# Bidirectional state-space scan and gated MLP with adaptive normalisation and output projection

A Trainium2 kernel in Tile, and a series of changes to it. Each change is traced through the code, then its result is given.

The kernel normalises and modulates the input, projects it with matmuls on `hi`/`lo` F32R pairs, and runs eight groups of a two-direction state-space scan before the gate and output stages; the last steps of the scan run during the first latent block. In the scan part, each pass over `REST` streams the weights of one tile through `half`, accumulates in a PSUM tile and calls `plan_tile`. That call puts the steps of the tile on a list with planned times, and `pump` emits the due steps in time order between matmuls. A tile with 512 columns advances the clock by 8 × 1.3 = 10.4 and a latent one by 8 × 0.65 = 5.2, so the planned times fix the code order on every engine. Semaphores come from Tile, and tiles that share a tag follow one another through its slots.

## The inputs

The reference program's inputs, by name, type and shape:

~~~text
x: float32 [1, 256, 2048]
c: float32 [1, 2048]
ctx: float32 [1, 256, 2048]
c_ctx: float32 [2048]
w_ada: float32 [1, 2048, 6144]
b_ada: float32 [1, 6144]
g_pre: float32 [1, 2048]
g_post: float32 [1, 2048]
w_in: float32 [1, 2048, 12352]
conv_w: float32 [1, 5, 4096]
conv_b: float32 [1, 4096]
dt_bias: float32 [1, 2, 32]
a_log: float32 [1, 2, 32]
d_skip: float32 [1, 32]
g_ssd: float32 [1, 2048]
g_v: float32 [1, 2048]
w_s: float32 [1, 16, 128, 128]
b_s: float32 [1, 16, 128]
g_mlp: float32 [1, 2048]
w_out: float32 [1, 4096, 2048]
~~~

## The kernel

This version passes the check below. Parts that the changes do not touch are left out, as marked.

~~~python
from contextlib import ExitStack
import concourse.bass as bass
import concourse.tile as tile
from concourse import mybir
from concourse.masks import make_identity
from concourse._compat import with_exitstack
F32 = mybir.dt.float32
F32R = mybir.dt.float32r
BF16 = mybir.dt.bfloat16
AF = mybir.ActivationFunctionType
ALU = mybir.AluOpType
PSUM = bass.MemoryType.PSUM
P = 128
D = 2048
KT = D // P
TOK = 512
EPS = 1e-6
NGRP = 8
FIRST = (0, 1, 2, 3, 12, 13, 15)
REST = tuple(i for i in range(32) if i not in FIRST)
NST = len(FIRST)
WST = 64 + NST * P
WH = 64 + 3 * P
NSING = 4
LAST = (-1, 4, 5, 0, 1, 2, 3, 6)
WSSD = (0, 1, 2, 3, 4, 12, 5, 6, 13, 7, 8, 14, 9, 10, 15, 11)
C_BADA, C_GPRE, C_GSSD, C_GMLP, C_BS, C_CW, C_CB, NPC = 0, 48, 64, 80, 96, 112, 272, 304
def _tile_order():
    order = []
    for g in range(NGRP):
        order += [2 * g, 2 * g + 1, 16 + g, 24 + g]
    return order
# ... lines 33 to 52 left out
):
    nc = tc.nc
    ORDER = _tile_order()
    def mkpool(**kw):
        return tc.tile_pool(reuse_waits="tile", **kw)
# ... lines 58 to 60 left out
    def load_raw(src, name):
        raw = wp["raw"].tile([P, 2048], F32, tag="raw", name=name)
        nc.sync.dma_start(raw, src)
        return raw
    def split(raw, n, name):
        hi = wp["spl"].tile([P, n], F32R, tag="hi", name=f"hi_{name}")
        lo = wp["spl"].tile([P, n], F32R, tag="lo", name=f"lo_{name}")
        nc.scalar.copy(hi, raw)
        nc.vector.tensor_tensor(lo, raw, hi.bitcast(F32), op=ALU.subtract)
        return hi, lo
    ypad = ctx.enter_context(mkpool(name="ypad", bufs=1, side="right"))
    ypad.tile([P, 120], F32, name="ypad")
    ypool = ctx.enter_context(mkpool(name="ypool", bufs=1, side="right"))
    y = ypool.tile([P, 2, D], F32, tag="big16", name="y")
# ... lines 75 to 81 left out
    pc = cpool.tile([P, NPC], F32, name="pc")
    nc.scalar.dma_start(pc, pcols)
    dtc = stp.tile([P, 64], F32, name="dtc")
    ident = cpool.tile([P, P], F32, name="ident")
    make_identity(nc, ident)
    ones = cpool.tile([P, P], F32, name="ones")
    nc.vector.memset(ones, 1.0)
    def tri(pool, name, sgn, strict):
        t = pool.tile([P, P], F32, name=name)
        nc.gpsimd.memset(t, 1.0)
        nc.gpsimd.affine_select(
            out=t, in_=t, pattern=[[sgn, P]], compare_op=ALU.is_gt if strict else ALU.is_ge,
            fill=0.0, base=0, channel_multiplier=-sgn,
        )
        return t
# ... lines 97 to 100 left out
    dsk = cpool.tile([P, 32], F32, name="dsk")
    hb = stp.tile([P, KT, 2], F32, name="hb")
    ha = stp.tile([P, KT, 2], F32, name="ha")
    bsc1 = stp.tile([P, KT], F32, name="bsc1")
    nc.vector.scalar_tensor_tensor(bsc1, pc[:, C_BADA + 16 : C_BADA + 32], 1.0, pc[:, C_GPRE : C_GPRE + 16],
                                   op0=ALU.add, op1=ALU.mult)
    gate = cpool.tile([P, 48], F32, name="gate")
    nc.gpsimd.memset(gate, 0.0)
    cpool.tile([P, 64], F32, name="cpad")
    hhi = [hpool.tile([P, TOK], F32R, name=f"hhi{k}") for k in range(KT)]
    hlo = [hpool.tile([P, TOK], F32R, name=f"hlo{k}") for k in range(KT)]
    def mm3(ps, whi, wlo, k, start, stop, lat_only=False):
        s = slice(256, 512) if lat_only else slice(0, 512)
        nc.tensor.matmul(ps, lhsT=whi, rhs=hhi[k][:, s], start=start, stop=False)
        nc.tensor.matmul(ps, lhsT=whi, rhs=hlo[k][:, s], start=False, stop=False)
        nc.tensor.matmul(ps, lhsT=wlo, rhs=hhi[k][:, s], start=False, stop=stop)
    def bc(ap, axis, n):
        u = ap.unsqueeze(axis)
        shp = list(u.shape)
        shp[axis] = n
        return u.to_broadcast(shp)
    def yseg(j):
        return y[:, j // 4, (j % 4) * 512 : (j % 4 + 1) * 512]
# ... lines 124 to 131 left out
    A = yseg(7)[:, 320:384]
# ... lines 133 to 135 left out
    def spt(shape, name):
        return sps.tile(shape, F32, tag="s", name=name)
    xT = stx.tile([P, KT, TOK], F32, name="xT")
    epsc = stp.tile([P, 1], F32, name="epsc")
    nc.vector.memset(epsc, EPS)
    sc = stp.tile([P, KT, 32], F32, name="sc")
    nc.vector.memset(sc, 0.0)
    sc2 = stp.tile([P, KT, 2], F32, name="sc2")
    nc.sync.dma_start(sc2, ccols)
    sel = stp.tile([P, 4, 32], F32, name="sel")
# ... lines 146 to 148 left out
    UNITS = [(kt,) for kt in range(NSING)] + [(m, m + 1) for m in range(NSING, KT, 2)]
    def ada_place(ci):
        if ci < 2 * NSING:
            return ci // 2, 64, 8 * (ci % 2), 8
        return (ci - 2 * NSING) // 4 + NSING, 128, 4 * (ci % 4), 4
    def ada_load(*cs):
        for ci in cs:
            ada_raw[ci] = load_raw(wada[ci], f"ada_{ci}")
    ada_ps = {}
    def ada_rows(c):
        u, k0 = c // 2, 8 * (c % 2)
        if k0 == 0:
            ada_ps[u] = spt([P, 512], f"psada{u}")
        ps = ada_ps[u]
        raw = ada_raw.pop(c)
        for kk in range(8):
            g = kk % 4
            nc.tensor.matmul(ps[32 * g : 32 * g + 32, 0:256], lhsT=sc[:, k0 + kk, :], rhs=raw[:, kk * 256 : (kk + 1) * 256],
                             start=k0 == 0 and kk < 4, stop=k0 > 0 and kk >= 4)
    def ada_keep(u):
        cp = st2.tile([P, 256], F32, tag="cp", name=f"adac{u}")
        nc.vector.tensor_copy(cp, ada_ps[u][:, 0:256])
        ada_ps[u] = cp, ada_ps[u][:, 256:260]
    def ada_sum(u):
        cp, pt = ada_ps[u]
        for q in range(2):
            nc.tensor.matmul(pt[:, 2 * q : 2 * q + 2], lhsT=cp[:, q * P : (q + 1) * P], rhs=sel[:, 0, 0:2],
                             start=True, stop=True)
    def ada_one(u):
        pt = ada_ps.pop(u)[1]
        nc.scalar.activation(ha[:, u, :], pt[:, 0:2], AF.Identity, bias=bsc1[:, u : u + 1],
                             scale=pc[:, C_GPRE + u : C_GPRE + u + 1])
        nc.scalar.activation(hb[:, u, :], pt[:, 2:4], AF.Identity, bias=pc[:, C_BADA + u : C_BADA + u + 1])
    def ada_mm(ci):
        u, n, k0, nk = ada_place(ci)
        if k0 == 0:
            ada_ps[u] = spt([P, 512], f"psada{u}")
        ps = ada_ps[u]
        raw = ada_raw.pop(ci)
        for kk in range(nk):
            k = k0 + kk
            for g in range(4):
                o = (kk * 4 + g) * n
                nc.tensor.matmul(ps[32 * g : 32 * g + 32, 0:n], lhsT=sc[:, k, :], rhs=raw[:, o : o + n],
                                 start=k == 0, stop=k == KT - 1)
    def ada_fin(u):
        ps = ada_ps.pop(u)
        n = 64 * len(UNITS[u])
        ada_ps[u] = tr = st2.tile([P, 128], F32, tag="row", name=f"adat{u}")
        nc.vector.transpose(tr[:, 0:n], ps[:, 0:n])
        ada_ab(u, 0)
    def ada_ab(u, q):
        kt, tr = UNITS[u][q], ada_ps[u]
        nc.scalar.activation(ha[:, kt, :], tr[:, 64 * q : 64 * q + 2], AF.Identity, bias=bsc1[:, kt : kt + 1],
                             scale=pc[:, C_GPRE + kt : C_GPRE + kt + 1])
        nc.scalar.activation(hb[:, kt, :], tr[:, 64 * q + 32 : 64 * q + 34], AF.Identity,
                             bias=pc[:, C_BADA + kt : C_BADA + kt + 1])
    ET = mybir.EngineType
# ... lines 207 to 209 left out
    def wst_load(kt):
        w = st3.tile([P, WST], F32, tag="wst", name=f"wst{kt}")
        nc.sync.dma_start(w, wst[kt])
        wraw[kt] = w
# ... lines 214 to 216 left out
    def ada_load2(c):
        ada_raw[c] = raw = wp["raw"].tile([P, 2048], F32, tag="raw", name=f"ada_{c}")
        for hf in range(2):
            nc.sync.dma_start(raw[:, hf * 1024 : (hf + 1) * 1024], wada[c][:, hf * 1024 : (hf + 1) * 1024])
    ada_load2(1)
    wraw[0] = st3.tile([P, WST], F32, tag="wst", name="wst0")
# ... lines 223 to 231 left out
    def warm(*ns):
        for n in ns:
            nc.tensor.matmul(psw[:, 0:n], lhsT=ones, rhs=ones[:, 0:1].to_broadcast([P, n]), start=True, stop=True)
# ... lines 235 to 253 left out
    rc = stp.tile([P, KT], F32, name="rc")
# ... lines 255 to 263 left out
    for i in range(6):
        psx.append(spt([P, 512], f"psx{i}") if i < 4 else acp.tile([P, 512], F32, tag="acc", name=f"psx{i}"))
# ... lines 266 to 268 left out
    def split_hi(kt, a=0, b=WST):
        if a == 0:
            sp0[kt] = (wp["spl"].tile([P, WST + 64], F32R, tag="hi", name=f"hi_st{kt}"),
                       wp["spl"].tile([P, WST - 64], F32R, tag="lo", name=f"lo_st{kt}"))
        nc.scalar.copy(sp0[kt][0][:, 64 + a : 64 + b], wraw[kt][:, a:b])
    def split_dt(kt):
        hi = sp0[kt][0]
        nc.vector.tensor_tensor(hi[:, 0:64], wraw[kt][:, 0:64], hi[:, 64:P].bitcast(F32), op=ALU.subtract)
    def split_lo(kt, a=64, b=WST):
        hi, lo = sp0[kt]
        nc.vector.tensor_tensor(lo[:, a - 64 : b - 64], wraw[kt][:, a:b], hi[:, 64 + a : 64 + b].bitcast(F32), op=ALU.subtract)
    def make_h(kt):
        sl = (slice(256, 512), slice(0, 256))
        for v, s in enumerate(sl):
            nc.vector.scalar_tensor_tensor(xT[:, kt, s], xT[:, kt, s], ha[:, kt, v : v + 1], rb[:, s],
                                           op0=ALU.mult, op1=ALU.mult)
        for v, s in enumerate(sl):
            nc.scalar.activation(hhi[kt][:, s], xT[:, kt, s], AF.Identity, bias=hb[:, kt, v : v + 1])
        for v, s in enumerate(sl):
            nc.vector.scalar_tensor_tensor(hlo[kt][:, s], xT[:, kt, s], hb[:, kt, v : v + 1],
                                           hhi[kt][:, s].bitcast(F32), op0=ALU.add, op1=ALU.subtract)
    def dt_tok():
        nc.scalar.copy(zdt, psdt)
        ps = spt([P, 4, 64], "pstok")
        for t in range(4):
            nc.tensor.matmul(ps[:, slot[t], :], lhsT=zdt[:, t * P : (t + 1) * P], rhs=fold, start=True, stop=True)
        nc.vector.tensor_tensor(zt.rearrange("p (t h) -> p t h", t=4), ps, bc(dtc, 1, 4), op=ALU.add)
# ... lines 296 to 323 left out
    STEPS = {"a": ada_mm, "f": ada_fin, "f2": lambda u: ada_ab(u, 1), "r": ada_rows, "k": ada_keep, "g": ada_sum, "o": ada_one,
             "h": make_h, "c": split_hi, "d": split_dt, "l": split_lo,
             "l1": lambda n: split_lo(n, 64, WH), "l2": lambda n: split_lo(n, WH)}
    def dt_mm(kt, low):
        nc.tensor.matmul(psdt, lhsT=sp0[kt][0][:, 0:P], rhs=(hhi, hlo)[low][kt], start=kt == 0 and not low,
                         stop=kt == KT - 1 and bool(low))
# ... lines 330 to 377 left out
    cv3 = cvs.enter_context(mkpool(name="cv3", bufs=3))
    stream = [wxbc[i] for i in range(len(REST))] + [wlat[i] for i in range(64)]
    stream += [wout[16 + j] for j in range(16)] + [wout[j] for j in WSSD]
    hold = {2 * (len(stream) - 16 + n) + hf: 4 * (j - 12) + 2 * hf
            for n, j in enumerate(WSSD) if j >= 12 for hf in range(2)}
    raws, halves = {}, {}
    pos = [0, 0]
    def load_to(n):
        while pos[0] < min(n, len(stream)):
            raws[pos[0]] = load_raw(stream[pos[0]], f"w{pos[0]}")
            pos[0] += 1
    def raw_half(u):
        load_to(u // 2 + 3)
        return raws[u // 2][:, (u % 2) * 1024 : (u % 2 + 1) * 1024]
    def split_hi(u):
        raw = raw_half(u)
        hi = wp["spl"].tile([P, 1024], F32R, tag="hi", name=f"hi_w{u}")
        nc.scalar.copy(hi, raw)
        halves[u] = (hi, None)
    def split_lo(u):
        hi = halves[u][0]
        lo = wp["spl"].tile([P, 1024], F32R, tag="lo", name=f"lo_w{u}")
        nc.vector.tensor_tensor(lo, raw_half(u), hi.bitcast(F32), op=ALU.subtract)
        halves[u] = (hi, lo)
    def split_to(n):
        while pos[1] < min(n, 2 * len(stream)):
            u = pos[1]
            raw = raw_half(u)
            if u in hold:
                for q in range(2):
                    rq, t = raw[:, q * 512 : (q + 1) * 512], hold[u] + q
                    nc.scalar.copy(hhi[t], rq)
                    nc.vector.tensor_tensor(hlo[t], rq, hhi[t].bitcast(F32), op=ALU.subtract)
            else:
                halves[u] = split(raw, 1024, f"w{u}")
            pos[1] += 1
    def half(u):
        if pos[1]:
            split_to(u + 4)
        else:
            later(0.1, lambda: split_hi(u + 3))
            later(1.4, lambda: split_lo(u + 3))
        return halves.pop(u)
    queue = []
    now = [0.0]
    seq = [0]
    def later(dt, fn):
        queue.append((now[0] + dt, seq[0], fn))
        seq[0] += 1
    def pump(dt=0.0, flush=False):
        now[0] += dt
        while True:
            due = [q for q in queue if flush or q[0] <= now[0]]
            if not due:
                return
            q = min(due)
            queue.remove(q)
            q[2]()
    done = {}
    def conv_tile(i, src, d0, ds):
        ch = ORDER[i]
# ... lines 439 to 442 left out
        T = {}
        def tap0():
            if ch < 16:
                o = cv3.tile([P, n], F32, tag="xs", name=f"xbc{i}")
            else:
                o = cv2.tile([P, n], F32, tag="cs" if lat else "bs", name=f"xbc{i}")
            nc.scalar.activation(o, src, AF.Identity, bias=pc[:, C_CB + i : C_CB + i + 1], scale=cw[:, 2:3])
            T["o"] = o
        def taps():
# ... lines 452 to 454 left out
            for k in (0, 1, 3, 4):
                s = k - 2
                parts = [(o4, src4, 64)]
                if not lat:
                    parts.append((o[:, 0:256], src[:, 0:256], 256))
                for (a, z, w) in parts:
                    o0, o1 = max(0, -s), w - max(0, s)
                    ao = a[..., o0:o1]
                    zi = z[..., o0 + s : o1 + s]
                    nc.vector.scalar_tensor_tensor(ao, zi, cw[:, k : k + 1], ao, op0=ALU.mult, op1=ALU.add)
        def silu():
            nc.scalar.activation(T["o"], T["o"], AF.Silu)
            done[i] = T["o"]
        later(d0, tap0)
        later(d0 + 0.9, taps)
        later(d0 + ds, silu)
    dtt = cv1.tile([P, 4, 64], F32, name="dtt")
    ed = cv1.tile([P, 384], F32, name="ed")
    acol = yseg(7)[:, 384:512].rearrange("p (a h) -> p a h", a=4)
    arow = yseg(6)[0:32].rearrange("p (a q) -> p a q", a=4)
    acs = drp.tile([32, 4 * P], F32, name="acs")
    eu = ed.rearrange("p (u h) -> p u h", h=32)
    def wctx(t, d):
        return eu[:, 4 + t if d == 0 else t]
    def wlt(d):
        return eu[:, 3 - d]
    eac = ed[:, 192:320].rearrange("p (c d h) -> p c d h", c=2, d=2)
    eat = ed[:, 320:384].rearrange("p (d h) -> p d h", d=2)
    def dt_all():
        nc.scalar.activation(A, A, AF.Exp)
# ... lines 485 to 488 left out
        split_hi(1)
        nc.vector.tensor_scalar(s1, e, 2.0, None, op0=ALU.add)
        nc.vector.reciprocal(s1, s1)
        split_hi(2)
        nc.vector.tensor_tensor(s1, s1, e, op=ALU.mult)
        nc.vector.tensor_tensor(s2, s1, s1, op=ALU.mult)
        nc.vector.tensor_scalar(pl, s2, 2.0 / 15.0, None, op0=ALU.mult)
        split_lo(1)
        for m in (13, 11, 9, 7, 5, 3):
            nc.vector.scalar_tensor_tensor(pl, pl, 2.0 / m, s2, op0=ALU.add, op1=ALU.mult)
        nc.vector.scalar_tensor_tensor(pl, pl, 2.0, s1, op0=ALU.add, op1=ALU.mult)
        nc.vector.scalar_tensor_tensor(dtt.rearrange("p t h -> p (t h)"), zt, 0.0, pl, op0=ALU.max, op1=ALU.add)
        nc.vector.scalar_tensor_tensor(at, dtt, -1.0, bc(A, 1, 4), op0=ALU.mult, op1=ALU.mult)
        split_lo(2)
    def dt_decay():
# ... lines 504 to 506 left out
        terms = [
            (tri_lt, slice(0, 3), slice(3, 8, 2)),
            (tri_gt, slice(3, 6), slice(0, 5, 2)),
            (ones, slice(1, 5, 3), slice(3, 5)),
            (tri_le, slice(6, 9, 2), slice(0, 7, 6)),
            (tri_ge, slice(7, 10, 2), slice(1, 8, 6)),
            (ones, slice(10, 12), slice(0, 8, 7)),
        ]
        for n, (m, dst, src) in enumerate(terms):
            nc.tensor.matmul(pu[:, dst, :], lhsT=m, rhs=a8[:, src, :], start=n == 0, stop=n == len(terms) - 1)
        nc.scalar.activation(ed, psd, AF.Exp)
    def dt_weights():
        d8 = dtt.rearrange("p t (d h) -> p (t d) h", d=2)
        nc.vector.tensor_tensor(eu[:, 0:3], eu[:, 0:3], d8[:, 3:8:2], op=ALU.mult)
        nc.vector.tensor_tensor(eu[:, 3:6], eu[:, 3:6], d8[:, 0:5:2], op=ALU.mult)
    def dt_rows():
        psa = spt([32, 4, P], "psa")
        for d in range(2):
            for c in range(2):
                nc.tensor.matmul(psa[:, d * 2 + c, :], lhsT=at[:, 3 * c, d * 32 : (d + 1) * 32],
                                 rhs=tri_le if d == 0 else tri_ge, start=True, stop=True)
        nc.scalar.copy(arow, psa)
    def dt_out():
        nc.gpsimd.dma_start(acs, arow.rearrange("h a q -> h (a q)"))
        row_load(0)
    def dt_cols():
        pst = spt([P, 4, 32], "pst")
        for a in range(4):
            nc.tensor.transpose(pst[:, a, :], arow[:, a, :], ident[0:32, 0:32])
        nc.scalar.mul(acol, pst, -1.0)
    rows_ = {}
    def row_load(g):
        if g >= NGRP:
            return
        R = cv1.tile([P, 4, 2, 2, P], F32, tag="R", name=f"R{g}")
        nc.gpsimd.dma_start(R.rearrange("p h d c q -> p (h d c q)"),
                            acs[4 * g : 4 * g + 4, :].rearrange("h x -> (h x)").unsqueeze(0).partition_broadcast(P))
        rows_[g] = R
    gs_ = {}
    def hp(ap):
        return ap.rearrange("p (h q) -> p h q", h=4)
    def ssd_x(g, xi):
        S = gs_.setdefault(g, {})
        if xi == 0:
            S["xk"] = cv2.tile([P, 4, 256], F32, tag="xk", name=f"xk{g}")
        xk = S["xk"]
        xt = done.pop(4 * g + xi)
        p = spt([P, 4, P], f"ptx{g}{xi}")
        for t in range(4):
            nc.tensor.transpose(p[:, t, :], xt[:, t * P : (t + 1) * P], ident)
        S["ptx", xi] = p
    def ssd_xc(g, xi):
        nc.scalar.copy(gs_[g]["xk"][:, :, xi * P : (xi + 1) * P], gs_[g]["ptx", xi])
    def ssd_w(g, n):
        S = gs_[g]
        if n == 0:
            S["xw"] = [cv1.tile([P, 2, 2, 256], F32R, tag=f"xw{v}", name=f"xw{v}{g}") for v in range(2)]
        if n == 2:
            S["xl"] = [cv1.tile([P, 2, 256], F32R, tag=f"yo{v}", name=f"xl{v}{g}") for v in range(2)]
        xk, h4 = S["xk"], slice(4 * g, 4 * g + 4)
        S["xf"] = xf = cv1.tile([P, 2, 256], F32, tag="xf", name=f"xf{g}{n}")
        for d in range(2):
            nc.gpsimd.tensor_tensor(hp(xf[:, d, :]), hp(xk[:, 2 + d if n == 2 else n, :]),
                                    bc((wlt(d) if n == 2 else wctx(n, d))[:, h4], 2, 64), op=ALU.mult)
    def ssd_ws(g, n):
        S = gs_[g]
        hi, lo = S["xl"] if n == 2 else [v[:, n] for v in S["xw"]]
        nc.scalar.copy(hi, S["xf"])
        nc.vector.tensor_tensor(lo, S["xf"], hi.bitcast(F32), op=ALU.subtract)
    def ssd_b(g):
        bt = done[4 * g + 2]
        bk = [cv1.tile([P, 4, P], F32R, tag=f"bk{v}", name=f"bk{v}{g}") for v in range(2)]
        p = spt([P, 4, P], f"ptb{g}")
        for t in range(4):
            nc.tensor.transpose(p[:, t, :], bt[:, t * P : (t + 1) * P], ident)
        S = gs_.setdefault(g, {})
        S["bk"], S["ptb"] = bk, p
    def ssd_bc(g):
        hi, lo = gs_[g]["bk"]
        nc.scalar.copy(hi, gs_[g]["ptb"])
        nc.vector.tensor_tensor(lo, gs_[g]["ptb"], hi.bitcast(F32), op=ALU.subtract)
    def ssd_d(g, c, h2):
        R = rows_[g]
        for h in (h2, h2 + 1):
            for d in range(2):
                nc.scalar.activation(R[:, h, d, c, :], R[:, h, d, c, :], AF.Identity,
                                     bias=acol[:, 2 * d + c, 4 * g + h : 4 * g + h + 1])
    def ssd_min(g, c):
        R = rows_[g]
        if c == 0:
            gs_.setdefault(g, {})["E"] = cv1.tile([P, 2, 4, P], F32, tag="E", name=f"E{g}")
        nc.vector.tensor_tensor(gs_[g]["E"][:, c], R[:, :, 0, c, :], R[:, :, 1, c, :], op=ALU.min)
        if c == 1:
            row_load(g + 1)
    def ssd_e(g):
        E = gs_[g]["E"]
        nc.scalar.activation(E, E, AF.Exp)
    def plan_d(d0, g, step):
        if g < NGRP:
            for n in range(4):
                later(d0 + n * step, lambda n=n: ssd_d(g, n // 2, 2 * (n % 2)))
    def plan_e(d0, g):
        if g < NGRP:
            later(d0, lambda: ssd_min(g, 0))
            later(d0 + 0.7, lambda: ssd_min(g, 1))
            later(d0 + 2, lambda: ssd_e(g))
    def ssd_cb(g):
        S = gs_[g]
        bt, ct = done[4 * g + 2], done[4 * g + 3]
        pcb = spt([P, 2, P], f"pcb{g}")
        for c in range(2):
            nc.tensor.matmul(pcb[:, c, :], lhsT=bt[:, 256 + c * P : 384 + c * P], rhs=ct[:, c * P : (c + 1) * P],
                             start=True, stop=True)
        S["pcb"] = pcb
    def ssd_cbm(g):
        S = gs_[g]
        cbf = cv1.tile([P, 2, P], F32, tag="cbf", name=f"cbf{g}")
        cbb = cv1.tile([P, 2, P], F32, tag="cbb", name=f"cbb{g}")
        nc.vector.tensor_tensor(cbb, S["pcb"], bc(tri_ge, 1, 2), op=ALU.mult)
        nc.vector.tensor_tensor(cbf, S["pcb"], bc(tri_le, 1, 2), op=ALU.mult)
        S["cbf"], S["cbb"] = cbf, cbb
    def ssd_states(g):
        S = gs_[g]
        bk, xw, xl = S["bk"], S["xw"], S["xl"]
        psc = spt([P, 2, 256], f"psc{g}")
        parts = ((0, 0), (0, 1), (1, 0))
        for t in range(2):
            for n, (a, b) in enumerate(parts):
                nc.tensor.matmul(psc, lhsT=bk[a][:, t, :], rhs=xw[b][:, t], start=t + n == 0, stop=t == 1 and n == 2)
        psl = spt([P, 2, 256], f"psl{g}")
        for d in range(2):
            for n, (a, b) in enumerate(parts):
                nc.tensor.matmul(psl[:, d, :], lhsT=bk[a][:, 2 + d, :], rhs=xl[b][:, d, :], start=n == 0, stop=n == 2)
        S["psc"], S["psl"] = psc, psl
    def ssd_hc(g):
        S = gs_[g]
        S["hs"] = cv1.tile([P, 2, 2, 256], F32, tag="xw1", name=f"hs{g}")
        nc.scalar.copy(S["hs"].rearrange("p c d x -> p (c d) x")[:, 0:4:3, :], S["psc"])
    def ssd_hd(g):
        hs, h4 = gs_[g]["hs"], slice(4 * g, 4 * g + 4)
        for d in range(2):
            c = 1 - d
            nc.gpsimd.tensor_tensor(hp(hs[:, c, d, :]), hp(hs[:, 1 - c, d, :]), bc(eat[:, d, h4], 2, 64), op=ALU.mult)
    def ssd_hl(g):
        S = gs_[g]
        for d in range(2):
            hd = S["hs"][:, 1 - d, d, :]
            nc.vector.tensor_tensor(hd, S["psl"][:, d, :], hd, op=ALU.add)
    def ssd_mb(g, c):
        S = gs_[g]
        M = cv1.tile([P, 4, P], F32, tag="M", name=f"M{g}{c}")
        nc.gpsimd.tensor_tensor(M, bc(S["cbb"][:, c, :], 1, 4),
                                bc(dtt[:, 3 * c, 32 + 4 * g : 36 + 4 * g], 2, P), op=ALU.mult)
        S["M"] = M
    def ssd_m(g, c):
        S = gs_[g]
        E, M = S["E"], S["M"]
        for h in range(4):
            nc.vector.scalar_tensor_tensor(M[:, h, :], S["cbf"][:, c, :], dtt[:, 3 * c, 4 * g + h : 4 * g + h + 1],
                                           M[:, h, :], op0=ALU.mult, op1=ALU.add)
        nc.vector.tensor_tensor(E[:, c], M, E[:, c], op=ALU.mult)
    def yg(g, c):
        return y[:, c, g * 256 : (g + 1) * 256]
    def ssd_sk(g):
        for c in range(2):
            nc.gpsimd.tensor_tensor(hp(yg(g, c)), hp(gs_[g]["xk"][:, 2 + c, :]), bc(dsk[:, 4 * g : 4 * g + 4], 2, 64),
                                    op=ALU.mult)
    def ssd_o(g):
        S = gs_[g]
        ct, hs = done[4 * g + 3], S["hs"]
        S["pso"] = [spt([P, 2, 256], f"pso{g}{c}") for c in range(2)]
        for c in range(2):
            nc.tensor.matmul(S["pso"][c], lhsT=ct[:, c * P : (c + 1) * P], rhs=hs[:, c], start=True, stop=True)
    def ssd_yo(g, c):
        S = gs_[g]
        h4 = slice(4 * g, 4 * g + 4)
        yo = cv1.tile([P, 2, 256], F32, tag=f"yo{c}", name=f"yo{g}{c}")
        nc.vector.tensor_tensor(yo.rearrange("p d (h q) -> p d h q", h=4),
                                S["pso"][c].rearrange("p d (h q) -> p d h q", h=4),
                                bc(eac[:, c, :, h4], 3, 64), op=ALU.mult)
        S["yo", c] = yo
    def ssd_ya(g, c):
        yo = gs_[g]["yo", c]
        for d in range(2):
            nc.gpsimd.tensor_tensor(yg(g, c), yg(g, c), yo[:, d, :], op=ALU.add)
    def ssd_yd(g):
        S = gs_[g]
        E, xk = S["E"], S["xk"]
        ps = spt([P, 2, 2, P], f"psy{g}")
        for c in range(2):
            for q in range(2):
                for hh in range(2):
                    h = 2 * q + hh
                    nc.tensor.matmul(ps[64 * hh : 64 * hh + 64, c, q, :], lhsT=xk[:, 2 + c, h * 64 : (h + 1) * 64],
                                     rhs=E[:, c, h, :], start=True, stop=True)
        S["psy"] = ps
    def ssd_yc(g):
        S = gs_[g]
        S["yc"] = cv1.tile([P, 2, 2, P], F32, tag="M", name=f"yc{g}")
        nc.scalar.copy(S["yc"], S["psy"])
    def ssd_yt(g):
        S = gs_[g]
        S["pty"] = spt([P, 2, 2, P], f"pty{g}")
        for c in range(2):
            for q in range(2):
                nc.tensor.transpose(S["pty"][:, c, q, :], S["yc"][:, c, q, :], ident)
    def ssd_yf(g):
        ya = y[:, :, g * 256 : (g + 1) * 256]
        nc.vector.tensor_tensor(ya, ya, gs_[g]["pty"].rearrange("p c q k -> p c (q k)"), op=ALU.add)
    def plan_tile(i, src, d0=0.0, ds=5.2, tx=7.0, tw=1.5, late=0.0, td=0.0):
        g, r = divmod(i, 4)
        conv_tile(i, src, d0, ds)
        if r < 2:
            later(d0 + tx, lambda: ssd_x(g, r))
            later(d0 + tx + 0.7, lambda: ssd_xc(g, r))
        if r == 1:
            for n in range(3):
                later(d0 + tx + tw + 2.7 * n, lambda n=n: ssd_w(g, n))
                later(d0 + tx + tw + 2.7 * n + 1.3, lambda n=n: ssd_ws(g, n))
            later(d0 + tx + tw + 7.5, lambda: ssd_sk(g))
        if r == 2:
            later(d0 + tx, lambda: ssd_b(g))
            later(d0 + tx + 0.7, lambda: ssd_bc(g))
        if r == 3:
            d0 += late
            for t, fn in [(6, ssd_cb), (6, ssd_states), (6.9, ssd_cbm), (7.6, lambda g: ssd_mb(g, 0)), (8, ssd_hc),
                          (8.7, ssd_hd), (9.4, ssd_hl), (9.5, lambda g: ssd_m(g, 0)), (11.2, lambda g: ssd_mb(g, 1)),
                          (12, ssd_o), (12.2, lambda g: ssd_m(g, 1)), (13.9, lambda g: ssd_yo(g, 0)),
                          (14.5, lambda g: ssd_yo(g, 1)), (14.7, lambda g: ssd_ya(g, 0)), (15.3, lambda g: ssd_ya(g, 1)),
                          (16 + td, ssd_yd), (16.9 + td, ssd_yc),
                          (18.6 + td, ssd_yt), (19.3 + td, ssd_yf)]:
                later(d0 + t, lambda fn=fn: fn(g))
            plan_d(d0 + 11, g + 1, 1.5)
            plan_e(d0 + 17, g + 1)
    dt_all()
    later(7.5, dt_rows)
    later(8, dt_decay)
    later(8.1, dt_out)
    later(9, dt_weights)
    later(9.2, dt_cols)
    later(2.5, lambda: nc.scalar.copy(zq[2], psx[6]))
    plan_tile(0, psx[0], 5, ds=7.5, tx=9.5)
    plan_tile(1, psx[1], 12.5, ds=8.5, tx=12.3)
    plan_tile(2, psx[2], 23.5, ds=7.5, tx=11.5)
    plan_tile(3, psx[3], 29, ds=5, late=2)
    plan_d(17, 0, 1.3)
    plan_e(22.5, 0)
    plan_tile(12, zq[0], 70, ds=7, tx=9)
    plan_tile(13, zq[1], 80, ds=7, tx=12.5)
    for n, i in enumerate(REST):
        lat = ORDER[i] >= 24
        ps = acp.tile([P, 256 if lat else 512], F32, tag="acc", name=f"psx{i}")
        for hf in range(2):
            whi, wlo = half(2 * n + hf)
            for kk in range(8):
                k = 8 * hf + kk
                w = slice(kk * P, (kk + 1) * P)
                mm3(ps, whi[:, w], wlo[:, w], k, k == 0, k == KT - 1, lat)
                if kk % 2:
                    pump(0.65 if lat else 1.3)
        if i < 8:
            plan_tile(i, ps, ds=7, tx=11.5 if i == 4 else 9, tw=17 if i == 5 else 12, late=12)
        else:
            plan_tile(i, ps, td=1.3 if i < 12 else 0, tw=6 if i == 17 else 1.5)
        if i == 14:
            plan_tile(15, zq[2], 8, late=10)
    ssq = cpool.tile([P, 3, 2, 4], F32, name="ssq")
    rr = cpool.tile([P, 3, 2], F32, name="rr")
    def rms(i):
        nc.vector.tensor_reduce(rr[:, i, :], ssq[:, i], axis=mybir.AxisListType.X, op=ALU.add)
        nc.vector.tensor_scalar(rr[:, i, :], rr[:, i, :], 1.0 / D, EPS, op0=ALU.mult, op1=ALU.add)
        nc.scalar.activation(rr[:, i, :], rr[:, i, :], AF.Sqrt)
        nc.vector.reciprocal(rr[:, i, :], rr[:, i, :])
    lt = ExitStack()
    gs = ExitStack()
    L_ = {}
    def open_lat():
        cvs.close()
        L_["big"] = ctx.enter_context(mkpool(name="big", bufs=2, side="right"))
        L_["lt2"] = lt.enter_context(mkpool(name="lt2", bufs=2))
        gsp = gs.enter_context(mkpool(name="gsp", bufs=1))
        L_["vt"] = L_["big"].tile([P, 2, D], F32, tag="b16", name="vt")
        L_["cb2"] = gsp.tile([P, D], F32, name="cb2")
        L_["junk2"] = gsp.tile([P, D], BF16, name="junk2")
        nc.gpsimd.dma_start(L_["cb2"], crow.partition_broadcast(P))
        nc.scalar.activation(L_["cb2"], L_["cb2"], AF.Silu)
    def gate_tile(j):
        raw = load_raw(wada[2 * KT + j], f"gate{j}")
        nc.vector.scalar_tensor_tensor(L_["junk2"], raw, 1.0, L_["cb2"], op0=ALU.mult, op1=ALU.mult,
                                       accum_out=gate[:, j : j + 1])
    def gate_bcast():
        gs.close()
        gp = ctx.enter_context(mkpool(name="gp", bufs=1, side="right"))
        G = gp.tile([P, D], F32, name="G")
        L_["G"] = G
        nc.gpsimd.dma_start(G, gpost.partition_broadcast(P))
        nc.vector.tensor_tensor(gate[:, 0:16], gate[:, 0:16], pc[:, C_BADA + 32 : C_BADA + 48], op=ALU.add)
        nc.vector.tensor_copy(gate[:, 32:48], gate[:, 0:16])
        gh = gp.tile([48, P], F32R, name="gh")
        gl = gp.tile([48, P], F32R, name="gl")
        g1 = gp.tile([48, P], F32R, name="g1")
        gd = gp.tile([48, 4, P], F32R, name="gd")
        gk = gp.tile([48, KT], F32, name="gk")
        nc.scalar.copy(g1, ones[0:48])
        nc.vector.tensor_tensor(gk, ident[0:48, 0:16], ident[0:48, 32:48], op=ALU.add)
        def rows():
            ps = spt([48, P], "psgt")
            nc.tensor.matmul(ps, lhsT=gate, rhs=ident, start=True, stop=True)
            nc.scalar.copy(gh, ps)
            nc.vector.tensor_tensor(gl, ps, gh.bitcast(F32), op=ALU.subtract)
            nc.vector.tensor_copy(gh[32:48], gl[32:48].bitcast(F32))
        def expand(j):
            nc.vector.tensor_tensor(gd, bc(gh.bitcast(F32), 1, 4), bc(gk[:, 4 * j : 4 * j + 4], 2, P), op=ALU.mult)
        def spread(j):
            p = spt([P, 512], f"pg{j}")
            nc.tensor.matmul(p, lhsT=g1, rhs=gd, start=True, stop=True)
            gb = G[:, j * 512 : (j + 1) * 512]
            nc.vector.tensor_tensor(gb, p, gb, op=ALU.mult)
            if j < 3:
                expand(j + 1)
# ... lines 827 to 830 left out
    def trans_split(src, j4, pair, gcol, dst_hi, dst_lo, nm):
# ... lines 832 to 836 left out
        for jj in range(2):
# ... lines 838 to 840 left out
            nc.vector.scalar_tensor_tensor(dst_lo(j), p[:, jj, :], gc, dst_hi(j).bitcast(F32),
                                           op0=ALU.mult, op1=ALU.subtract)
    def lat_v(j4, pa):
        cols = slice(j4 * 512, (j4 + 1) * 512)
        for tk in range(2):
            nc.scalar.copy(L_["vt"][:, tk, cols], pa[tk])
            sqj = L_["lt2"].tile([P, 512], BF16, tag="sqj", name=f"sqv{j4}{tk}")
            nc.scalar.activation(sqj, pa[tk], AF.Square, accum_out=ssq[:, 0, tk, j4 : j4 + 1])
        if j4 == 3:
            rms(0)
    def lat_vn(j4):
        cols = slice(j4 * 512, (j4 + 1) * 512)
        gvb = L_["lt2"].tile([P, 512], F32, tag="gvb", name=f"gvb{j4}")
        nc.gpsimd.dma_start(gvb, gv[:, cols].partition_broadcast(P))
        ws = L_["lt2"].tile([P, 4, P], F32, tag="ws", name=f"ws{j4}")
        nc.gpsimd.dma_start(ws, wsp[:, 4 * j4 : 4 * j4 + 4, :])
        for tk in range(2):
            vb = L_["vt"][:, tk, cols]
            nc.vector.scalar_tensor_tensor(vb, vb, rr[:, 0, tk : tk + 1], gvb, op0=ALU.mult, op1=ALU.mult)
        L_["ws"] = ws
    def lat_sg(j4):
        ws = L_["ws"]
        L_["sg"] = []
        for tk in range(2):
            p = spt([P, 512], f"psg{j4}{tk}")
            for gi in range(4):
                g = 4 * j4 + gi
                nc.tensor.matmul(p[:, gi * P : (gi + 1) * P], lhsT=ws[:, gi, :],
                                 rhs=L_["vt"][:, tk, g * P : (g + 1) * P], start=True, stop=True)
            L_["sg"].append(p)
    def lat_u(j4, pa):
        for tk in range(2):
            ub = L_["lt2"].tile([P, 512], F32, tag="uz", name=f"ub{j4}{tk}")
            nc.scalar.copy(ub, pa[tk])
            p = L_["sg"][tk]
            for gi in range(4):
                g = 4 * j4 + gi
                s = slice(gi * P, (gi + 1) * P)
                nc.vector.scalar_tensor_tensor(L_["vt"][:, tk, g * P : (g + 1) * P], p[:, s],
                                               pc[:, C_BS + g : C_BS + g + 1], ub[:, s], op0=ALU.add, op1=ALU.mult)
    def lat_z(kind, j4, pa):
        src = L_["vt"] if kind == 2 else y
        cols = slice(j4 * 512, (j4 + 1) * 512)
        if kind == 3 and j4 == 0:
            L_["yah"] = L_["big"].tile([P, KT, 256], F32R, tag="b16", name="yah")
            L_["yal"] = L_["big"].tile([P, KT, 256], F32R, tag="b16", name="yal")
        for tk in range(2):
            sz = L_["lt2"].tile([P, 512], F32, tag="uz", name=f"sz{kind}{j4}{tk}")
# ... lines 889 to 891 left out
            sqj = L_["lt2"].tile([P, 512], BF16, tag="sqj", name=f"sq{kind}{j4}{tk}")
# ... lines 893 to 895 left out
    def lat_t(kind, j4, pair):
        if kind == 2:
            trans_split(L_["vt"], j4, pair, C_GMLP, lambda j: hhi[j][:, 0:256], lambda j: hlo[j][:, 0:256], "m")
        else:
            yah, yal = L_["yah"], L_["yal"]
            trans_split(y, j4, pair, C_GSSD, lambda j: yah[:, j, :], lambda j: yal[:, j, :], "a")
    base = 2 * len(REST)
    for blk in range(16):
        kind, j4 = divmod(blk, 4)
        if blk == 0:
            pa = [acp.tile([P, 512], F32, tag="acc", name="pa00"), spt([P, 512], "pa01")]
        elif blk % 2 == 0:
            pa = [acp.tile([P, 512], F32, tag="acc", name=f"pa{blk}{tk}") for tk in range(2)]
# ... lines 909 to 913 left out
        for u in range(8):
            whi, wlo = half(base + blk * 8 + u)
            for kk in range(2):
                k = 2 * u + kk
                w = slice(kk * 512, (kk + 1) * 512)
                for tk in range(2):
                    t = slice(256 + tk * P, 256 + (tk + 1) * P)
                    nc.tensor.matmul(pa[tk], lhsT=hhi[k][:, t], rhs=whi[:, w], start=k == 0, stop=False)
                    nc.tensor.matmul(pa[tk], lhsT=hhi[k][:, t], rhs=wlo[:, w], start=False, stop=False)
                    nc.tensor.matmul(pa[tk], lhsT=hlo[k][:, t], rhs=whi[:, w], start=False, stop=k == KT - 1)
                pump(1.3)
            if blk == 0 and u == 7:
                pump(flush=True)
                man.close()
                pos[1] = max(halves) + 1
                open_lat()
            if 1 <= blk < 9 and u % 4 == 1:
                gate_tile((blk - 1) * 2 + u // 4)
        if kind == 0:
            later(0, lambda j4=j4, pa=pa: lat_v(j4, pa))
        elif kind == 1:
            later(0, lambda j4=j4, pa=pa: lat_u(j4, pa))
        else:
# ... lines 937 to 941 left out
    base += 128
    pump(flush=True)
    lt.close()
    op1 = ctx.enter_context(mkpool(name="op1", bufs=1))
    op2 = ctx.enter_context(mkpool(name="op2", bufs=2))
    G, yah, yal = L_["G"], L_["yah"], L_["yal"]
    ob = ypool.tile([P, 2, D], F32, tag="big16", name="ob")
    oss = op1.tile([P, 2, 5], F32, name="oss")
    ro = op1.tile([P, 2], F32, name="ro")
    def oproj(hf, banks, order):
        live = {}
        for (j, tk, b) in order:
# ... lines 954 to 964 left out
            nc.tensor.matmul(p, lhsT=yl[:, t], rhs=whi[:, w], start=False, stop=hf == 0 and j == 15)
    def ofinish(tk, b, c0=0, n=512, own=None):
        t = slice(tk * P, (tk + 1) * P)
        p = bk1[tk * 4 + b][:, c0 : c0 + n] if own is None else own
        for j in range(12, 16):
            wh, wl = (h[4 * (j - 12) + b][:, c0 : c0 + n] for h in (hhi, hlo))
            nc.tensor.matmul(p, lhsT=yah[:, j, t], rhs=wh, start=own is not None and j == 12, stop=False)
            nc.tensor.matmul(p, lhsT=yah[:, j, t], rhs=wl, start=False, stop=False)
            nc.tensor.matmul(p, lhsT=yal[:, j, t], rhs=wh, start=False, stop=j == 15)
    plain = [(j, tk, b) for j in range(16) for b2 in (0, 2) for tk in range(2) for b in (b2, b2 + 1)]
    bk0 = [acp.tile([P, 512], F32, tag="acc", name=f"pm{i}") if i < 2 else spt([P, 512], f"pm{i}") for i in range(8)]
# ... lines 976 to 979 left out
    bk1 = [acp.tile([P, 512], F32, tag="acc", name=f"pq{i}") if i < 2 else spt([P, 512], f"pq{i}") for i in range(8)]
# ... lines 981 to 984 left out
    epso = op1.tile([P, 2], F32, name="epso")
# ... lines 986 to 988 left out
    def o_add(p, tk, c0, n):
        o = ob[:, tk, c0 : c0 + n]
        nc.vector.scalar_tensor_tensor(o, p, rr[:, 2, tk : tk + 1], o, op0=ALU.mult, op1=ALU.add)
    def o_sq(tk, i, c0, n):
        sqj = op2.tile([P, 512], BF16, tag="sqo", name=f"sqo{tk}{i}")
        nc.scalar.activation(sqj[:, 0:n], ob[:, tk, c0 : c0 + n], AF.Square, accum_out=oss[:, tk, i : i + 1])
    def o_gate(tk, c0, n):
        b, q = divmod(c0, 512)
        if q == 0:
            ogs[tk, b] = op2.tile([P, 512], F32, tag="og", bufs=5, name=f"og{tk}{b}")
        nc.vector.tensor_tensor(ogs[tk, b][:, q : q + n], ob[:, tk, c0 : c0 + n], L_["G"][:, c0 : c0 + n], op=ALU.mult)
    def o_sum(tk, b):
        o_add(bk1[tk * 4 + b], tk, 512 * b, 512)
        o_sq(tk, b, 512 * b, 512)
        o_gate(tk, 512 * b, 512)
    def o_rec(tk):
        nc.vector.reciprocal(ro[:, tk : tk + 1], ro[:, tk : tk + 1])
    def o_out(tk, b, q):
        cs = slice(b * 512, (b + 1) * 512)
        xb = xf[tk][:, cs]
        nc.vector.scalar_tensor_tensor(xb, ogs[tk, b], ro[:, tk : tk + 1], xb, op0=ALU.mult, op1=ALU.add)
        q.dma_start(out[tk * P : (tk + 1) * P, cs], xb)
# ... lines 1011 to 1014 left out
    pr = acp.tile([P, 512], F32, tag="acc", name="pr")[:, 0:256]
# ... lines 1016 to 1042 left out
    dg = op1.tile([P, P], F32, name="dg")
# ... lines 1044 to 1051 left out
_INS = ["xch", "xtok", "ccols", "crow", "wada", "pcols", "dtp", "dskip", "gpost", "gv", "wst", "wxbc", "wlat", "wsp", "wout"]
_OUTS = [((256, 2048), "float32")]
# ... lines 1054 to 1096 left out
def kernel(**inputs):
# ... lines 1098 to 1105 left out
    for name in _INS:
        a = _np.ascontiguousarray(laid[name])
        arrays[f"in_{name}_dram"] = a
        args.append(nc.dram_tensor(f"in_{name}_dram", a.shape, _mybir.dt.from_np(a.dtype), kind="ExternalInput").ap())
    for n, (shape, dtype) in enumerate(_OUTS):
        dt = _mybir.dt.from_np(_np.dtype(dtype))
        args.append(nc.dram_tensor(f"out_{n}_dram", shape, dt, kind="ExternalOutput").ap())
# ... lines 1113 to 1117 left out
~~~

## The check

Each version is built for the chip and then run in the instruction-level simulator with its race detector on. The run must end, and the outputs must be finite and agree with the reference within bounds. A version can fail by a data race (a PSUM bank conflict among them), a semaphore race, a deadlock, NaN or inf, wrong values, a read of memory that it has not written, or a refusal by the build. The simulator fills memory that was never written with NaN and refuses most reads of bytes that still belong to an earlier tile. Tile gives a tile its slot at its first write; tiles of one tag take their slots in the order in which the code first writes them, while other ready work may be reordered; a deadlock over slots is found when the kernel is built.

## Change 1, to the kernel above

~~~diff
--- before.py
+++ after.py
@@ -564,7 +564,7 @@
         if n == 2:
             S["xl"] = [cv1.tile([P, 2, 256], F32R, tag=f"yo{v}", name=f"xl{v}{g}") for v in range(2)]
         xk, h4 = S["xk"], slice(4 * g, 4 * g + 4)
-        S["xf"] = xf = cv1.tile([P, 2, 256], F32, tag="xf", name=f"xf{g}{n}")
+        S["xf"] = xf = cv1.tile([P, 2, 256], F32, tag="M", name=f"xf{g}{n}")
         for d in range(2):
             nc.gpsimd.tensor_tensor(hp(xf[:, d, :]), hp(xk[:, 2 + d if n == 2 else n, :]),
                                     bc((wlt(d) if n == 2 else wctx(n, d))[:, h4], 2, 64), op=ALU.mult)
@@ -640,7 +640,7 @@
         S["psc"], S["psl"] = psc, psl
     def ssd_hc(g):
         S = gs_[g]
-        S["hs"] = cv1.tile([P, 2, 2, 256], F32, tag="xw1", name=f"hs{g}")
+        S["hs"] = cv1.tile([P, 2, 2, 256], F32, tag="hs", name=f"hs{g}")
         nc.scalar.copy(S["hs"].rearrange("p c d x -> p (c d) x")[:, 0:4:3, :], S["psc"])
     def ssd_hd(g):
         hs, h4 = gs_[g]["hs"], slice(4 * g, 4 * g + 4)
~~~

The change moves the `xf` tiles of `ssd_w` from tag `xf` to tag `M`, shared with `M` and `yc`, and gives `hs` its own tag in place of `xw1`. Two things are to be checked: whether each tile of tag `M` gets its last read without work that waits on a later `M` tile, and whether `cv1` has room for tag `hs`.

Several pools carry their slot counts in their names (`cv3` with `bufs=3`, `op1` with `bufs=1`), and by this pattern tag `M` of `cv1` has one slot. Tile 3 starts its group steps at 29 + 2 = 31. `ssd_m(0, 1)` reads the last `M` of group 0 at 43.2. `ssd_w(1, 0)` writes its `xf` at 20.8 + 9 + 17 = 46.8, `ssd_yc(0)` writes `yc` at 47.9, and `ssd_ws(1, 0)` reads that `xf` at 48.1.

So `nc.scalar.copy(S["yc"], S["psy"])` waits for the one slot, held by `xf`. That slot is freed after `nc.scalar.copy(hi, S["xf"])` and the subtraction that needs `hi`. This second copy stands behind the first on ScalarE, whose queue is strict FIFO by "PSUM — Partial Sum Buffer" of the Trainium skill. Each copy waits for the other, and the circle is closed.

Tag `hs` adds 4 KB per partition and tag `xf` gives 2 KB back, a growth of 2 KB. The circle stands whatever room is left.

Verdict: it deadlocks.

Result: the version deadlocked.

~~~text
DeadlockException: Deadlock detected!
Tile w10_2306 (needed by I-2307, InstDMACopy from kernel.py::63) is waiting for a slot of tag 'raw' of pool 'rawp' (bufs=4); all of that tag's slots are held by w6_1797, w7_1901, w8_2020, w9_2161.
Tile R2_2128 (needed by I-2129, InstDMACopy from kernel.py::542) is waiting for a slot of tag 'R' of pool 'cv1' (bufs=1); all of that tag's slots are held by R1_1760.
Tile yc0_2113 (needed by I-2114, InstTensorCopy from kernel.py::706) is waiting for a slot of tag 'M' of pool 'cv1' (bufs=1); all of that tag's slots are held by xf10_2091.
If the tiles on a line above must be live at the same time, raise bufs= for their tag or give some of them another tag.
  line 1113, in kernel: with _tile.TileContext(nc) as tc:
~~~

## Change 2, to the kernel above

~~~diff
--- before.py
+++ after.py
@@ -559,31 +559,41 @@
         nc.scalar.copy(gs_[g]["xk"][:, :, xi * P : (xi + 1) * P], gs_[g]["ptx", xi])
     def ssd_w(g, n):
         S = gs_[g]
-        if n == 0:
+        if g == 0:
+            if n == 0:
+                S["xw"] = cv1.tile([P, 2, 2, 256], F32, tag="xw0", name="xw")
+                S["xl"] = cv1.tile([P, 2, 256], F32, tag="yo0", name="xl")
+            xf = S["xl"] if n == 2 else S["xw"][:, n]
+        elif n == 0:
             S["xw"] = [cv1.tile([P, 2, 2, 256], F32R, tag=f"xw{v}", name=f"xw{v}{g}") for v in range(2)]
-        if n == 2:
+        if g and n == 2:
             S["xl"] = [cv1.tile([P, 2, 256], F32R, tag=f"yo{v}", name=f"xl{v}{g}") for v in range(2)]
         xk, h4 = S["xk"], slice(4 * g, 4 * g + 4)
-        S["xf"] = xf = cv1.tile([P, 2, 256], F32, tag="xf", name=f"xf{g}{n}")
+        if g:
+            S["xf"] = xf = cv1.tile([P, 2, 256], F32, tag="xf", name=f"xf{g}{n}")
         for d in range(2):
             nc.gpsimd.tensor_tensor(hp(xf[:, d, :]), hp(xk[:, 2 + d if n == 2 else n, :]),
                                     bc((wlt(d) if n == 2 else wctx(n, d))[:, h4], 2, 64), op=ALU.mult)
     def ssd_ws(g, n):
         S = gs_[g]
+        if g == 0:
+            return
         hi, lo = S["xl"] if n == 2 else [v[:, n] for v in S["xw"]]
         nc.scalar.copy(hi, S["xf"])
         nc.vector.tensor_tensor(lo, S["xf"], hi.bitcast(F32), op=ALU.subtract)
     def ssd_b(g):
         bt = done[4 * g + 2]
-        bk = [cv1.tile([P, 4, P], F32R, tag=f"bk{v}", name=f"bk{v}{g}") for v in range(2)]
+        bk = [cv1.tile([P, 4, P], F32R if g else F32, tag=f"bk{v}", name=f"bk{v}{g}") for v in range(2 if g else 1)]
         p = spt([P, 4, P], f"ptb{g}")
         for t in range(4):
             nc.tensor.transpose(p[:, t, :], bt[:, t * P : (t + 1) * P], ident)
         S = gs_.setdefault(g, {})
         S["bk"], S["ptb"] = bk, p
     def ssd_bc(g):
-        hi, lo = gs_[g]["bk"]
+        hi, lo = (gs_[g]["bk"] + [None])[:2]
         nc.scalar.copy(hi, gs_[g]["ptb"])
+        if g == 0:
+            return
         nc.vector.tensor_tensor(lo, gs_[g]["ptb"], hi.bitcast(F32), op=ALU.subtract)
     def ssd_d(g, c, h2):
         R = rows_[g]
@@ -630,13 +640,16 @@
         bk, xw, xl = S["bk"], S["xw"], S["xl"]
         psc = spt([P, 2, 256], f"psc{g}")
         parts = ((0, 0), (0, 1), (1, 0))
+        if g == 0:
+            parts, xw, xl = ((0, 0),), [xw], [xl]
+        e = len(parts) - 1
         for t in range(2):
             for n, (a, b) in enumerate(parts):
-                nc.tensor.matmul(psc, lhsT=bk[a][:, t, :], rhs=xw[b][:, t], start=t + n == 0, stop=t == 1 and n == 2)
+                nc.tensor.matmul(psc, lhsT=bk[a][:, t, :], rhs=xw[b][:, t], start=t + n == 0, stop=t == 1 and n == e)
         psl = spt([P, 2, 256], f"psl{g}")
         for d in range(2):
             for n, (a, b) in enumerate(parts):
-                nc.tensor.matmul(psl[:, d, :], lhsT=bk[a][:, 2 + d, :], rhs=xl[b][:, d, :], start=n == 0, stop=n == 2)
+                nc.tensor.matmul(psl[:, d, :], lhsT=bk[a][:, 2 + d, :], rhs=xl[b][:, d, :], start=n == 0, stop=n == e)
         S["psc"], S["psl"] = psc, psl
     def ssd_hc(g):
         S = gs_[g]
@@ -765,9 +778,9 @@
                 if kk % 2:
                     pump(0.65 if lat else 1.3)
         if i < 8:
-            plan_tile(i, ps, ds=7, tx=11.5 if i == 4 else 9, tw=17 if i == 5 else 12, late=12)
+            plan_tile(i, ps, ds=7, tx=11.5 if i == 4 else 9, tw=12, late=10)
         else:
-            plan_tile(i, ps, td=1.3 if i < 12 else 0, tw=6 if i == 17 else 1.5)
+            plan_tile(i, ps, td=1.3 if i < 12 else 0)
         if i == 14:
             plan_tile(15, zq[2], 8, late=10)
     ssq = cpool.tile([P, 3, 2, 4], F32, name="ssq")
~~~

The change runs group 0's states from single F32 tiles instead of F32R pairs, and shortens `late` and `tw` for several tiles. Two things are to be checked: whether `ssd_o(g)` can finish with `hs` in tag `xw1` before `ssd_ws(g + 1, 0)` needs that slot, and whether `ssd_states(0)` reads only written parts of `bk`, `xw` and `xl`, with matching dtypes.

`ssd_o(0)` is planned at 31 + 12 = 43. Tile 5 is planned when the clock is at 20.8, so `ssd_ws(1, 0)` comes at 20.8 + 9 + 12 + 1.3 = 43.1. For group 3, tile 15 starts its steps at 83.2 + 8 + 10 = 101.2, which puts `ssd_o(3)` at 113.2; `ssd_ws(4, 0)` comes at 104 + 7 + 1.5 + 1.3 = 113.8. Groups 1 and 2 read at 58.4 and 84.8 against 67 and 95.3. `pump` takes the smallest time first, so each `ssd_o(g)` stands in the code before the write that needs `xw1`, and the wait points backward.

In group 0, `ssd_w` writes `S["xw"][:, n]` for n = 0 and 1 and `S["xl"]` for n = 2, both values of `d` each time. `ssd_bc` fills `bk[0]` from all four transposes. `ssd_states(0)` has `parts` `((0, 0),)`, so it reads index 0 only, never the absent second halves. Both operands are F32, and `e = 0` sets `stop` on the last product. Every operand is written, in one dtype.

Verdict: it passes the check.

Result: the version passed the check.

## Change 3, on top of change 2

This one passes the check and is taken as given; later changes start from it.

~~~diff
--- before.py
+++ after.py
@@ -651,20 +651,45 @@
             for n, (a, b) in enumerate(parts):
                 nc.tensor.matmul(psl[:, d, :], lhsT=bk[a][:, 2 + d, :], rhs=xl[b][:, d, :], start=n == 0, stop=n == e)
         S["psc"], S["psl"] = psc, psl
+    def ssd_ct(g):
+        S = gs_[g]
+        if g == 0:
+            S["ct"] = [done[3]]
+            return
+        ct = done[4 * g + 3]
+        hi, lo = S["ct"] = [cv1.tile([P, 256], F32R, tag=f"ct{v}", name=f"ct{v}{g}") for v in range(2)]
+        nc.scalar.copy(hi, ct)
+        nc.vector.tensor_tensor(lo, ct, hi.bitcast(F32), op=ALU.subtract)
+    def slots(S, v, n):
+        h = S["hs"][v].rearrange("p c d x -> p (c d) x")
+        return h[:, 0:4:3, :] if n == 0 else h[:, 1:3, :]
     def ssd_hc(g):
         S = gs_[g]
-        S["hs"] = cv1.tile([P, 2, 2, 256], F32, tag="xw1", name=f"hs{g}")
-        nc.scalar.copy(S["hs"].rearrange("p c d x -> p (c d) x")[:, 0:4:3, :], S["psc"])
+        S["hs"] = [cv1.tile([P, 2, 2, 256], F32R if g else F32, tag=f"xw{v if g else 1}", name=f"hs{v}{g}")
+                   for v in range(2 if g else 1)]
+        nc.scalar.copy(slots(S, 0, 0), S["psc"])
     def ssd_hd(g):
-        hs, h4 = gs_[g]["hs"], slice(4 * g, 4 * g + 4)
+        S, h4 = gs_[g], slice(4 * g, 4 * g + 4)
+        if g == 0:
+            for d in range(2):
+                nc.gpsimd.tensor_tensor(hp(S["hs"][0][:, 1 - d, d, :]), hp(S["hs"][0][:, d, d, :]), bc(eat[:, d, h4], 2, 64),
+                                        op=ALU.mult)
+            return
+        S["hd"] = cv1.tile([P, 2, 256], F32, tag="yo0", name=f"hd{g}")
         for d in range(2):
-            c = 1 - d
-            nc.gpsimd.tensor_tensor(hp(hs[:, c, d, :]), hp(hs[:, 1 - c, d, :]), bc(eat[:, d, h4], 2, 64), op=ALU.mult)
+            hd = S["hd"][:, 1 - d, :]
+            nc.vector.tensor_tensor(hp(hd), hp(S["psc"][:, d, :]), bc(eat[:, d, h4], 2, 64), op=ALU.mult)
+            nc.vector.tensor_tensor(hd, S["psl"][:, d, :], hd, op=ALU.add)
+        nc.scalar.copy(slots(S, 0, 1), S["hd"])
+        nc.vector.tensor_tensor(slots(S, 1, 0), S["psc"], slots(S, 0, 0).bitcast(F32), op=ALU.subtract)
     def ssd_hl(g):
         S = gs_[g]
-        for d in range(2):
-            hd = S["hs"][:, 1 - d, d, :]
-            nc.vector.tensor_tensor(hd, S["psl"][:, d, :], hd, op=ALU.add)
+        if g == 0:
+            for d in range(2):
+                hd = S["hs"][0][:, 1 - d, d, :]
+                nc.vector.tensor_tensor(hd, S["psl"][:, d, :], hd, op=ALU.add)
+            return
+        nc.vector.tensor_tensor(slots(S, 1, 1), S["hd"], slots(S, 0, 1).bitcast(F32), op=ALU.subtract)
     def ssd_mb(g, c):
         S = gs_[g]
         M = cv1.tile([P, 4, P], F32, tag="M", name=f"M{g}{c}")
@@ -686,10 +711,12 @@
                                     op=ALU.mult)
     def ssd_o(g):
         S = gs_[g]
-        ct, hs = done[4 * g + 3], S["hs"]
+        ct, hs = S["ct"], S["hs"]
         S["pso"] = [spt([P, 2, 256], f"pso{g}{c}") for c in range(2)]
         for c in range(2):
-            nc.tensor.matmul(S["pso"][c], lhsT=ct[:, c * P : (c + 1) * P], rhs=hs[:, c], start=True, stop=True)
+            for n, (a, b) in enumerate(((0, 0), (0, 1), (1, 0)) if g else ((0, 0),)):
+                nc.tensor.matmul(S["pso"][c], lhsT=ct[a][:, c * P : (c + 1) * P], rhs=hs[b][:, c],
+                                 start=n == 0, stop=n == 2 or g == 0)
     def ssd_yo(g, c):
         S = gs_[g]
         h4 = slice(4 * g, 4 * g + 4)
@@ -742,10 +769,10 @@
             later(d0 + tx + 0.7, lambda: ssd_bc(g))
         if r == 3:
             d0 += late
-            for t, fn in [(6, ssd_cb), (6, ssd_states), (6.9, ssd_cbm), (7.6, lambda g: ssd_mb(g, 0)), (8, ssd_hc),
-                          (8.7, ssd_hd), (9.4, ssd_hl), (9.5, lambda g: ssd_m(g, 0)), (11.2, lambda g: ssd_mb(g, 1)),
-                          (12, ssd_o), (12.2, lambda g: ssd_m(g, 1)), (13.9, lambda g: ssd_yo(g, 0)),
-                          (14.5, lambda g: ssd_yo(g, 1)), (14.7, lambda g: ssd_ya(g, 0)), (15.3, lambda g: ssd_ya(g, 1)),
+            for t, fn in [(6, ssd_cb), (6, ssd_states), (6.9, ssd_cbm), (7.6, lambda g: ssd_mb(g, 0)), (7.7, ssd_ct), (8, ssd_hc),
+                          (8.1, ssd_hd), (10.4, ssd_hl), (10.5, lambda g: ssd_m(g, 0)), (11.2, lambda g: ssd_mb(g, 1)),
+                          (12.4, ssd_o), (12.6, lambda g: ssd_m(g, 1)), (14.3, lambda g: ssd_yo(g, 0)),
+                          (14.9, lambda g: ssd_yo(g, 1)), (15, lambda g: ssd_ya(g, 0)), (15.6, lambda g: ssd_ya(g, 1)),
                           (16 + td, ssd_yd), (16.9 + td, ssd_yc),
                           (18.6 + td, ssd_yt), (19.3 + td, ssd_yf)]:
                 later(d0 + t, lambda fn=fn: fn(g))
@@ -778,9 +805,9 @@
                 if kk % 2:
                     pump(0.65 if lat else 1.3)
         if i < 8:
-            plan_tile(i, ps, ds=7, tx=11.5 if i == 4 else 9, tw=12, late=10)
+            plan_tile(i, ps, ds=7, tx=11.5 if i == 4 else 9, tw=17 if i == 5 else 12, late=12)
         else:
-            plan_tile(i, ps, td=1.3 if i < 12 else 0)
+            plan_tile(i, ps, td=1.3 if i < 12 else 0, tw=6 if i == 17 else 1.5)
         if i == 14:
             plan_tile(15, zq[2], 8, late=10)
     ssq = cpool.tile([P, 3, 2, 4], F32, name="ssq")
~~~

## Change 4, on top of change 3

~~~diff
--- before.py
+++ after.py
@@ -805,9 +805,9 @@
                 if kk % 2:
                     pump(0.65 if lat else 1.3)
         if i < 8:
-            plan_tile(i, ps, ds=7, tx=11.5 if i == 4 else 9, tw=17 if i == 5 else 12, late=12)
+            plan_tile(i, ps, ds=7, tx=11.5 if i == 4 else 9, tw=12, late=10)
         else:
-            plan_tile(i, ps, td=1.3 if i < 12 else 0, tw=6 if i == 17 else 1.5)
+            plan_tile(i, ps, td=1.3 if i < 12 else 0)
         if i == 14:
             plan_tile(15, zq[2], 8, late=10)
     ssq = cpool.tile([P, 3, 2, 4], F32, name="ssq")
~~~

The change alters only planned times: `tw` becomes 12 for tile 5 and 1.5 for tile 17, and `late` becomes 10 for tiles below 8. Two things are to be checked: whether `ssd_o(0)` can read `hs00` in tag `xw1` without waiting on work behind `ssd_ws(1, 0)`, and whether `ssd_o(3)` is done with `hs03` and `hs13` before `ssd_ws(4, 0)` takes their slots.

`ssd_ws(1, 0)` falls at 20.8 + 9 + 12 + 1.3 = 43.1 and `ssd_o(0)` at 31 + 12.4 = 43.4. The subtraction needs the `xw1` slot of `hs00`, so VectorE, a strict FIFO queue by the Trainium skill's "PSUM — Partial Sum Buffer", stops there until TensorE has run `ssd_o(0)`. The inputs of `ssd_o(0)` stand in front: `done[3]` at 34, and `hs00` from `ssd_hc`, `ssd_hd` and `ssd_hl` at 39, 39.1 and 41.4. The tiles before its `pso` pair in tag `s` (`pcb`, `psc`, `psl`, then `ptb` of group 1) are read by 41.4. The weight half streaming then was split by 32.6. `ssd_m(0, 1)` at 43.6 feeds none of these, so the wait ends.

For group 3, `ssd_hl(3)` completes `hs13` at 101.2 + 10.4 = 111.6, after `ssd_hd(3)` has completed `hs03`, and `ssd_o(3)` reads them at 113.6. `ssd_ws(4, 0)` comes at 104 + 7 + 1.5 + 1.3 = 113.8. Its copy takes `xw0` and its subtraction `xw1`, both behind matmuls already in the code, so these waits point backward.

Verdict: it passes the check.

Result: the version passed the check.
